# A change to a kernel

A Trainium2 kernel in Tile for eight cores. Each change is traced through the code before it is run; then its result is given, and at the end why.

## The inputs

From the reference program:

~~~python
D_MODEL = 1024
BATCH = 1
SEQ = 2048
DEPTH = 1
N_MIXERS = 2
HEAD_DIM = 64
MIX_WIDTH = 3 * D_MODEL // 4
MEM_WIDTH = D_MODEL - MIX_WIDTH
MEM_HEADS = 4
MEM_HEAD_DIM = MEM_WIDTH // MEM_HEADS
MEM_TOKENS = 256
RWKV_HEADS = MIX_WIDTH // HEAD_DIM
DECAY_LORA = 64
ICLR_LORA = 64
GATE_LORA = 128
RWKV_COLS = 3 * MIX_WIDTH + DECAY_LORA + ICLR_LORA + GATE_LORA
RWKV_IN = RWKV_COLS + MEM_WIDTH
DIFF_HEADS = MIX_WIDTH // (2 * HEAD_DIM)
DIFF_IN = 3 * MIX_WIDTH + MEM_WIDTH
D_FF = 4 * D_MODEL
N_RWKV_LAYERS = (DEPTH + N_MIXERS - 1) // N_MIXERS
N_DIFF_LAYERS = DEPTH // N_MIXERS
Q_BLOCK = 128
RMS_EPS = 1e-6
GN_EPS = 64e-5
kernel_name = "rwkv7_diffattn_alibi_memxattn_hybrid"
~~~

The reference program's inputs, by name, type and shape, before any split over the cores:

~~~text
x: bfloat16 [1, 2048, 1024]
mem: bfloat16 [1, 256, 1024]
norm_mix_g: bfloat16 [1, 1024]
norm_ffn_g: bfloat16 [1, 1024]
w_out: bfloat16 [1, 1024, 1024]
w_ff1: bfloat16 [1, 1024, 4096]
w_ff2: bfloat16 [1, 4096, 1024]
mem_norm_g: bfloat16 [1024]
w_mem_kv: bfloat16 [1024, 512]
mem_q_norm_g: bfloat16 [1, 64]
mem_k_norm_g: bfloat16 [1, 64]
rw_in: bfloat16 [1, 1024, 2816]
rw_mu: bfloat16 [1, 2560]
rw_w0: bfloat16 [1, 768]
rw_w2: bfloat16 [1, 64, 768]
rw_a0: bfloat16 [1, 768]
rw_a2: bfloat16 [1, 64, 768]
rw_g2: bfloat16 [1, 128, 768]
rw_k_k: bfloat16 [1, 768]
rw_k_a: bfloat16 [1, 768]
rw_r_k: bfloat16 [1, 12, 64]
rw_lnx_g: bfloat16 [1, 768]
rw_lnx_b: bfloat16 [1, 768]
df_in: bfloat16 [0, 1024, 2560]
df_q_norm_g: bfloat16 [0, 2, 64]
df_k_norm_g: bfloat16 [0, 2, 64]
df_lq1: bfloat16 [0, 64]
df_lk1: bfloat16 [0, 64]
df_lq2: bfloat16 [0, 64]
df_lk2: bfloat16 [0, 64]
df_subln_g: bfloat16 [0, 128]
~~~

## The kernel

This version passes the check below.

~~~python
import numpy as np
import ml_dtypes
import concourse.bass as bass
from concourse import mybir
BF = mybir.dt.bfloat16
F32 = mybir.dt.float32
A = mybir.AluOpType
AF = mybir.ActivationFunctionType
AX = mybir.AxisListType
P = 128
CW = float(np.exp(-0.5))
GROUPS = [list(range(8))]
def input_shard_spec():
    return {}
def _const_table():
    p = np.arange(128)
    q = p % 64
    c64 = np.arange(64)
    cols = []
    pos = {}
    def add(name, arr):
        pos[name] = (sum(a.shape[1] for a in cols), arr.shape[1])
        cols.append(arr.astype(np.float32))
    add("ident", np.eye(128))
    add("bones", (p[:, None] // 64) == (p[None, :] // 64))
    add("cmat", np.eye(128) - ((p[:, None] // 64) == (p[None, :] // 64)) / 64.0)
    i2 = q[:, None] == c64[None, :]
    add("i2", i2)
    st = q[:, None] < c64[None, :]
    inc = q[:, None] <= c64[None, :]
    low = q[:, None] > c64[None, :]
    add("mbt", np.concatenate([-1.0 * st, 1.0 * inc], axis=1))
    add("mkt", np.concatenate([1.0 * st, 1.0 * inc], axis=1))
    add("mab", -1.0 * low)
    def lev(m):
        return ((q[:, None] // m) % 2 == 1) & ((c64[None, :] // m) == (q[:, None] // m) - 1)
    l1 = lev(1)
    l1t = ((c64[None, :] // 1) % 2 == 1) & ((q[:, None]) == c64[None, :] - 1)
    add("m1", np.concatenate([l1, l1t], axis=1))
    add("mlev", np.concatenate([i2 | (((c64[None, :] // m) % 2 == 1) & ((q[:, None] // m) == (c64[None, :] // m) - 1)) for m in (2, 4, 8, 16, 32)], axis=1))
    rs = np.ones((128, 64))
    rs[:, 0] = 0.0
    add("reset", rs)
    add("ones", np.ones((128, 128)))
    return np.concatenate(cols, axis=1).astype(ml_dtypes.bfloat16), pos
class _Op:
    __slots__ = ("eng", "fn", "cost", "lat", "dma", "preds", "succs", "pri", "bonus", "ready", "left", "keep")
class _Program:
    def __init__(self, ap_type):
        self.ap_type = ap_type
        self.ops = []
        self.mem = {}
        self.spans = {}
        self.last = None
    def span(self, ap):
        if ap.symbolic:
            return (3, -1)
        key = (ap.offset, ap.ap, mybir.dt.size(ap.dtype))
        if key not in self.spans:
            (ps, pn), free = ap.ap[0], ap.ap[1:]
            p0, off = divmod(ap.offset, ps)
            idx = np.array([off])
            for st, n in free:
                idx = np.unique((idx[:, None] + st * np.arange(n)[None, :]).ravel())
            bits = 0
            for b in np.unique(idx * key[2] // 4):
                bits |= 1 << int(b)
            half = (1 if p0 < 64 else 0) | (2 if p0 + pn > 64 else 0)
            self.spans[key] = (half, bits)
        return self.spans[key]
    def add(self, eng, fn, outs, reads, cost, lat=0.0, dma=0, after=(), bonus=0.0, behind=()):
        o = _Op()
        o.eng, o.cost, o.lat, o.dma, o.bonus, o.succs = eng, cost, lat, dma, bonus, []
        i = len(self.ops)
        preds = {}
        if eng == "PE" and self.last == (i - 1, outs[0].tensor.name) and self.ops[-1].cost + cost < 0.45:
            o = self.ops[-1]
            i -= 1
            preds = o.preds
            o.fn, o.cost = o.fn + [fn], o.cost + cost
        else:
            self.ops.append(o)
            o.fn, o.preds = [fn], preds
        self.last = (i, outs[0].tensor.name) if eng == "PE" else None
        def edge(j, raw):
            if j == i:
                return
            p = self.ops[j]
            if p.eng == eng and not p.dma and not p.lat:
                d = 0.1 if raw and eng != "PE" else 0.0
            else:
                d = 0.17
            preds[j] = max(preds.get(j, 0.0), d)
        for aps, w in ((reads, False), (outs, True)):
            for ap in aps:
                if str(ap.space) == "DRAM":
                    continue
                h, b = self.span(ap)
                log = self.mem.setdefault(ap.tensor.name, [])
                keep = []
                for ent in log:
                    j, eh, eb, ew = ent
                    if (eh & h) and (eb & b) and j != i:
                        if w or ew:
                            edge(j, ew and not w)
                        if w and (eh | h) == h and (b == -1 or (eb | b) == b):
                            continue
                    keep.append(ent)
                keep.append((i, h, b, w))
                self.mem[ap.tensor.name] = keep
        for j in after:
            edge(j, False)
        for j in behind:
            preds.setdefault(j, -1.0)
        return i
    def schedule(self):
        ops = self.ops
        for i, o in enumerate(ops):
            o.left, o.ready = len(o.preds), 0.0
            for j in o.preds:
                ops[j].succs.append(i)
        for i in range(len(ops) - 1, -1, -1):
            o = ops[i]
            o.pri = max([ops[q].pri + ops[q].preds[i] for q in o.succs], default=0.0) + o.cost + o.lat
        free = {}
        ready = {}
        dma_free = 0.0
        flight = []
        for i, o in enumerate(ops):
            free[o.eng] = 0.0
            if not o.left:
                ready.setdefault(o.eng, []).append(i)
        order = []
        while True:
            best = None
            for e, lst in ready.items():
                if lst:
                    t = max(free[e], min(ops[i].ready for i in lst))
                    if best is None or t < best[0]:
                        best = (t, e)
            if best is None:
                break
            t, e = best
            i = max((i for i in ready[e] if ops[i].ready <= t + 1e-9), key=lambda i: (ops[i].pri + ops[i].bonus, -i))
            ready[e].remove(i)
            o = ops[i]
            end = t + o.cost
            free[e] = end
            done = end + o.lat
            if o.dma:
                if e != "Pool":
                    if len(flight) >= 8:
                        end = free[e] = max(end, flight[-8])
                dma_free = max(dma_free, end + 1.0) + o.dma / 330e3
                done = dma_free + 1.6
                if e != "Pool":
                    flight.append(done)
            order.append((t, i))
            for q in o.succs:
                c = ops[q]
                c.ready = max(c.ready, done + c.preds[i] if c.preds[i] >= 0 else end)
                c.left -= 1
                if not c.left:
                    ready.setdefault(c.eng, []).append(q)
        assert len(order) == len(ops)
        return order
class _Engine:
    def __init__(self, prog, name, real):
        self.prog, self.name, self.real = prog, name, real
    def __getattr__(self, m):
        prog, name, real = self.prog, self.name, getattr(self.real, m)
        def call(*args, after=(), bonus=0.0, behind=(), **kw):
            vals = list(args) + list(kw.values())
            aps = [v for v in vals if isinstance(v, prog.ap_type)]
            fn = lambda: real(*args, **kw)
            if not aps:
                return prog.add(name, fn, [], [], 1.3, after=after, bonus=bonus)
            out = kw["out"] if "out" in kw else aps[0]
            outs = [out] + ([kw["accum_out"]] if kw.get("accum_out") is not None else [])
            reads = [v for v in aps if all(v is not o for o in outs)]
            if any(v is out for v in vals[1:]):
                reads.append(out)
            n = 1
            for d in out.shape[1:]:
                n *= d
            nb = n * out.shape[0] * mybir.dt.size(out.dtype)
            if m == "dma_start":
                return prog.add(name, fn, outs, reads, 0.45 if name == "Pool" else 0.06, dma=nb, after=after, bonus=bonus, behind=behind)
            for r in reads:
                k = 1
                for d in r.shape[1:]:
                    k *= d
                if name == "DVE":
                    n = max(n, k)
            slow = any(str(v.space) == "PSUM" or v.dtype == F32 for v in [out] + reads if v.shape[-1] > 1)
            if name == "PE":
                cost = max(n, 50) * 0.00053
                if reads[0].shape[0] == 64:
                    cost *= 0.5
            elif name == "ACT":
                cost = 0.06 + n * 0.00083 + (0.09 if len(reads) > 1 else 0.0) + (0.09 if len(outs) > 1 else 0.0)
            elif name == "Pool":
                cost = 0.13 + n * 0.0019
            elif m == "tensor_tensor_scan":
                cost = 0.06 + 2 * n / 960.0
            elif m == "scalar_tensor_tensor":
                cost = 0.12 + n / 960.0
            else:
                cost = 0.06 + n / (960.0 if slow else 1920.0)
            return prog.add(name, fn, outs, reads, cost, after=after, bonus=bonus)
        return call
class _Recorder:
    def __init__(self, prog, nc):
        self.tensor = _Engine(prog, "PE", nc.tensor)
        self.vector = _Engine(prog, "DVE", nc.vector)
        self.scalar = _Engine(prog, "ACT", nc.scalar)
        self.gpsimd = _Engine(prog, "Pool", nc.gpsimd)
        self.sync = _Engine(prog, "SP", nc.sync)
def kernel(tc, ins, outs):
    nc = tc.nc
    out = outs[0]
    TOK = 256
    NCH = 4
    NG = 3
    HS = (slice(0, 64), slice(64, 128))
    tab, pos = _const_table()
    tab_d = nc.inline_tensor(tab, name="ctab")
    flag_np = np.ones((8, 128), np.float32)
    flag_np[0, :] = 0.0
    flag_d = nc.inline_tensor(flag_np, name="cflag")
    cst_p = tc.sbuf_pool(name="cst", bufs=1)
    wts_p = tc.sbuf_pool(name="wts", bufs=1)
    ps_p = tc.psum_pool(name="ps", bufs=1)
    cst, wts, psp = cst_p.__enter__(), wts_p.__enter__(), ps_p.__enter__()
    grp_p = tc.sbuf_pool(name="grp", bufs=1)
    grp = grp_p.__enter__()
    pid_sp = nc.sync.partition_id()
    pid_v = nc.vector.partition_id()
    PB = {"z": 2, "c2": 1, "c3": 1, "x": 1, "c0": 1, "c1": 1, "m": 1}
    bank = {(t, i): psp.tile([P, 512], F32, name="bank_%s%d" % (t, i)) for t, n in PB.items() for i in range(n)}
    prog = _Program(type(bank["m", 0]))
    R = _Recorder(prog, nc)
    turn = {}
    def view(flat, shape, dt):
        n = 1
        for d in shape[1:]:
            n *= d
        if flat.dtype != dt:
            flat = flat.bitcast(dt)
        ap = flat[0:shape[0], 0:n]
        if len(shape) > 2:
            ax = "abcd"[:len(shape) - 1]
            ap = ap.rearrange("p (%s) -> p %s" % (" ".join(ax), " ".join(ax)), **{a: d for a, d in zip(ax, shape[1:])})
        return ap
    def rotate(tag, n):
        i = turn.get(tag, 0)
        turn[tag] = i + 1
        return i % n
    def ps(shape, dt=F32, name="ps", tag="m"):
        return view(bank[tag, rotate("ps" + tag, PB[tag])], shape, dt)
    SHARE = {}
    for names, tag, n in (
        ("sw lnk lny", "f2", 2), ("rbm", "rbm", 1),
        ("xsq memt memT whi", "t4", 4), ("ev", "ev", 2), ("k", "k", 2), ("r", "r", 2), ("v", "v", 3),
        ("pr pT lnm xh wpr", "t2", 3),
        ("kr y", "kr", 2), ("sq ysq sqm rn rry", "sq", 3), ("g", "g", 1),
    ):
        for nm in names.split():
            SHARE[nm] = (tag, n)
    own = {}
    def G(name, shape, dt=BF, bufs=2, at=None):
        tag, bufs = SHARE.get(name, (name, bufs))
        i = rotate(tag, bufs) if at is None else at
        if (tag, i) not in own:
            n = mybir.dt.size(dt)
            for d in shape[1:]:
                n *= d
            own[tag, i] = grp.tile([P, 2064 if tag == "t4" else n // 2], BF, name="%s_%d" % (tag, i))
        return view(own[tag, i], shape, dt)
    def W(name, at, shape):
        if ("w", at) not in own:
            own["w", at] = wts.tile([P, 2048], BF, name="w_%d" % at)
        return view(own["w", at], shape, BF)
    pre = {}
    def act(stage, *args, **kw):
        return R.scalar.activation(*args, after=() if stage is None else (pre[stage],), **kw)
    x_in = ins["x"][0]
    pre["ln0"] = R.scalar.preload_act_table_set("natural_log_exp_and_others")
    xt = [cst.tile([P, 1024], BF, name="x%d" % a) for a in range(2)]
    xh = G("xh", (2, 1024))
    first = []
    R.vector.memset(xh[:], 0.0)
    ct = cst.tile([P, tab.shape[1]], BF, name="ct")
    R.scalar.dma_start(out=ct[:], in_=tab_d[:, :])
    for a in range(2):
        R.sync.dma_start(out=xt[a][:], in_=x_in[bass.ds(pid_sp * TOK + a * 128, 128), :], bonus=1e4)
    xblk = x_in.rearrange("(b p) d -> b p d", p=128)
    R.sync.dma_start(out=xh[0:1, :], in_=xblk[bass.ds((pid_sp * 2 + 15) % 16, 1), 127, :])
    def C(name):
        o, n = pos[name]
        return ct[:, o:o + n]
    ident = C("ident")
    i2 = C("i2")
    vpos = {}
    vt = [cst.tile([P, 128], BF, name="vt%d" % i) for i in range(2)]
    nrow = [0, 0]
    for i in range(2):
        R.vector.memset(vt[i][:], 0.0)
    def vload(i, name, ap, n, eng):
        vpos[name] = (i, nrow[i])
        j = eng.dma_start(out=vt[i][nrow[i]:nrow[i] + n, :], in_=ap, bonus=5e3)
        if i == 0:
            first.append(j)
        nrow[i] += n
    r128 = lambda ap: ap.rearrange("(j p) -> j p", p=128)
    vload(0, "gmix", r128(ins["norm_mix_g"][0]), 8, R.sync)
    vload(0, "mu", r128(ins["rw_mu"][0]), 20, R.sync)
    vload(0, "w0", r128(ins["rw_w0"][0]), 6, R.sync)
    vload(0, "a0", r128(ins["rw_a0"][0]), 6, R.sync)
    vload(0, "kk", r128(ins["rw_k_k"][0]), 6, R.sync)
    vload(0, "ka", r128(ins["rw_k_a"][0]), 6, R.sync)
    fl = cst.tile([P, 1], F32, name="fl")
    R.sync.dma_start(out=fl[:], in_=flag_d[bass.ds(pid_sp, 1), :].rearrange("a p -> p a"))
    vload(1, "rk", ins["rw_r_k"][0].rearrange("(j two) d -> j (two d)", two=2), 6, R.gpsimd)
    vload(1, "lg", r128(ins["rw_lnx_g"][0]), 6, R.gpsimd)
    vload(1, "lb", r128(ins["rw_lnx_b"][0]), 6, R.gpsimd)
    vload(1, "gffn", r128(ins["norm_ffn_g"][0]), 8, R.gpsimd)
    vload(1, "gmem", r128(ins["mem_norm_g"]), 8, R.gpsimd)
    for m, src in (("mq", "mem_q_norm_g"), ("mk", "mem_k_norm_g")):
        vpos[m] = (1, nrow[1])
        for hh in range(2):
            R.gpsimd.dma_start(out=vt[1][nrow[1]:nrow[1] + 1, hh * 64:hh * 64 + 64], in_=ins[src][0:1, :])
        nrow[1] += 1
    rw = ins["rw_in"][0].rearrange("(k p) c -> p k c", p=128)
    rwt = {}
    SLOT = {9: 0, 3: 1, 0: 2, 6: 3, 10: 4, 4: 6, 1: 7, 7: 0, 5: 1, 2: 2, 8: 3}
    def load_rw(g):
        t = W("rw", SLOT[g], [P, 8, 256])
        R.sync.dma_start(out=t[:], in_=rw[:, :, g * 256:g * 256 + 256], bonus=2e3 if g == 9 else 0.0, behind=first)
        rwt[g] = t
    load_rw(9)
    w2t = cst.tile([P, 768], BF, name="w2a2")
    R.sync.dma_start(out=w2t[0:64, :], in_=ins["rw_w2"][0], bonus=1e3, behind=first)
    R.sync.dma_start(out=w2t[64:128, :], in_=ins["rw_a2"][0], bonus=1e3, behind=first)
    g2t = cst.tile([P, 768], BF, name="g2")
    for g in (3, 0, 6):
        load_rw(g)
    load_rw(10)
    wkv = ins["w_mem_kv"].rearrange("(k p) c -> p k c", p=128)
    wkvt = []
    def load_kv(g):
        t = W("wkv", (5, 6)[g], [P, 8, 256])
        R.sync.dma_start(out=t[:], in_=wkv[:, :, g * 256:g * 256 + 256], behind=first)
        wkvt.append(t)
    load_kv(0)
    for g in (4, 1):
        load_rw(g)
    memt = G("memt", (P, 2, 1024), at=0)
    R.sync.dma_start(out=memt[:], in_=ins["mem"][0].rearrange("(a p) d -> p a d", p=128), behind=first)
    R.sync.dma_start(out=g2t[:], in_=ins["rw_g2"][0], behind=first)
    wov = ins["w_out"][0].rearrange("(g b p) c -> g p b c", b=2, p=128)
    wot = [None] * 4
    def load_wo(g):
        t = W("wo", (0, 1, 2, 7)[g], [P, 2, 1024])
        R.sync.dma_start(out=t[:], in_=wov[g])
        wot[g] = t
    vec = [None, None]
    def load_vec(i):
        pv = ps([P, nrow[i]], BF, name="pv", tag="z")
        R.tensor.transpose(pv[:], vt[i][0:nrow[i], :], ident[0:nrow[i], 0:nrow[i]])
        v = cst.tile([P, nrow[i]], F32, name="vec%d" % i)
        R.vector.tensor_copy(v[:], pv[:])
        vec[i] = v
    def Vr(name, n):
        i, c = vpos[name]
        return vec[i][:, c:c + n]
    def V(name, j):
        i, c = vpos[name]
        return vec[i][:, c + j:c + j + 1]
    eps = cst.tile([P, 3], F32, name="eps")
    R.gpsimd.memset(eps[:, 0:1], 1e-6)
    R.gpsimd.memset(eps[:, 1:2], 64e-5)
    R.gpsimd.memset(eps[:, 2:3], float(15.0 * np.log(2.0)))
    rz = cst.tile([P, 512], BF, name="rz")
    R.gpsimd.tensor_copy(rz[:].rearrange("p (a b) -> p a b", a=8), C("reset")[:, None, :].to_broadcast([P, 8, 64]))
    wz = cst.tile([P, 256], BF, name="wz")
    R.vector.memset(wz[:], 0.0)
    def warm(n):
        pw_ = ps([P, 256], name="pwarm", tag="x")
        for i in range(2 * n):
            R.tensor.matmul(pw_[:], lhsT=wz[:, 0:128], rhs=wz[:], start=True, stop=True)
    def transpose_raw(dst, src, eng):
        rows = src.shape[0]
        pt = ps([P, 8, rows], BF, name="ptr", tag="z")
        for k in range(8):
            R.tensor.transpose(pt[:, k, :], src[:, k * 128:k * 128 + 128], ident[0:rows, 0:rows])
        if eng is nc.scalar:
            R.scalar.copy(dst, pt[:])
        else:
            R.vector.tensor_copy(dst, pt[:])
    def rstd_bcast(rb, src, n, stage):
        sq = G("xsq", (P, 8, n), at=0)
        R.vector.tensor_tensor(sq[:], src, src, A.mult)
        pm = ps([P, n], name="pms", tag="z")
        for k in range(8):
            R.tensor.matmul(pm[:], lhsT=C("ones"), rhs=sq[:, k, :], start=(k == 0), stop=(k == 7))
        act(stage, rb, pm[:], AF.Ln, bias=eps[:, 0:1], scale=1.0 / 1024)
        return act(stage, rb, rb, AF.Exp, scale=-0.5)
    xT = cst.tile([P, 8, 258], BF, name="xT")
    hT = cst.tile([P, 8, 258], BF, name="hT")
    rb = cst.tile([P, 258], F32, name="rb")
    warm(8)
    transpose_raw(xT[:, :, 2:130], xt[0][:], nc.scalar)
    transpose_raw(xT[:, :, 130:258], xt[1][:], nc.vector)
    xhT = cst.tile([P, 8, 2], BF, name="xhT")
    transpose_raw(xhT[:], xh[:], nc.vector)
    R.gpsimd.tensor_copy(xT[:, :, 1:2], xhT[:, :, 0:1])
    sqx = G("xsq", (P, 8, 258), at=1)
    pm = ps([P, 257], name="pms", tag="z")
    for sl in (slice(130, 258), slice(1, 130)):
        R.vector.tensor_tensor(sqx[:, :, sl], xT[:, :, sl], xT[:, :, sl], A.mult)
    for sl in (slice(130, 258), slice(1, 130)):
        for k in range(8):
            R.tensor.matmul(pm[:, sl.start - 1:sl.stop - 1], lhsT=C("ones"), rhs=sqx[:, k, sl], start=(k == 0), stop=(k == 7))
    act("ln0", rb[:, 1:258], pm[:], AF.Ln, bias=eps[:, 0:1], scale=1.0 / 1024)
    last_exp = act("ln0", rb[:, 1:258], rb[:, 1:258], AF.Exp, scale=-0.5)
    warm(6)
    load_vec(0)
    oka = cst.tile([P, 6], F32, name="oka")
    R.vector.tensor_scalar(oka[:], Vr("ka", 6), -1.0, 1.0, A.mult, A.add)
    omu = cst.tile([P, 20], F32, name="omu")
    R.vector.tensor_scalar(omu[:], Vr("mu", 20), -1.0, 1.0, A.mult, A.add)
    R.vector.tensor_tensor(rb[:, 1:2], rb[:, 1:2], fl[:], A.mult)
    for k in range(8):
        R.vector.scalar_tensor_tensor(hT[:, k, 1:258], xT[:, k, 1:258], V("gmix", k), rb[:, 1:258], A.mult, A.mult)
    def split_weights(w, gname, at):
        hi = G("whi", (P, 8, 256), at=at)
        for k4 in range(4):
            pr = G("wpr", (P, 2, 256), F32)
            ks = slice(k4 * 2, k4 * 2 + 2)
            R.gpsimd.tensor_tensor(pr[:], w[:, ks, :], Vr(gname, 8)[:, ks][:, :, None].to_broadcast([P, 2, 256]), A.mult)
            R.scalar.copy(hi[:, ks, :], pr[:])
            R.gpsimd.tensor_tensor(w[:, ks, :], pr[:], hi[:, ks, :], A.subtract)
        return hi, w
    def proj(ctile, dst):
        pz = ps([P, 257], name="pz", tag="z")
        w = rwt[ctile // 2]
        o = (ctile % 2) * 128
        for k in range(8):
            R.tensor.matmul(pz[:], lhsT=w[:, k, o:o + 128], rhs=hT[:, k, 1:258], start=(k == 0), stop=(k == 7))
        tmp = G("sh", (P, TOK), bufs=3)
        act(None, tmp[:], pz[:, 0:TOK], AF.Copy, scale=V("mu", ctile))
        R.vector.scalar_tensor_tensor(dst, pz[:, 1:257], omu[:, ctile:ctile + 1], tmp[:], A.mult, A.add)
    lo = cst.tile([P, 2, TOK], BF, name="lora")
    for i in range(2):
        proj(18 + i, lo[:, i, :])
    load_rw(7)
    f8 = lambda t: t[:].rearrange("p j (c t) -> p (j c) t", c=NCH)
    f1 = lambda t: t[:].rearrange("p a b -> p (a b)")
    SH = (P, 2, TOK)
    SU = (P, 8, 64)
    D = [dict() for _ in range(NG)]
    def projs(g):
        k_, r_, v_ = G("k", SH), G("r", SH), G("v", SH)
        for i in range(2):
            proj(6 + 2 * g + i, k_[:, i, :])
        for i in range(2):
            proj(2 * g + i, r_[:, i, :])
        for i in range(2):
            proj(12 + 2 * g + i, v_[:, i, :])
        D[g].update(k=k_, r=r_, v=v_)
    projs(0)
    for g in (5, 2, 8):
        load_rw(g)
    pre["sig"] = R.scalar.preload_act_table_set("sigmoid_and_others", after=(last_exp,))
    sigs = []
    sigs.append(act("sig", lo[0:64, 0, :], lo[0:64, 0, :], AF.Tanh))
    css, as_ = [], []
    for g in range(NG):
        pw = ps([P, 2, TOK], name="pw", tag=("c0", "c1", "c2")[g])
        pw2 = ps([P, 2, TOK], name="pw2", tag=("c3", "m", "x")[g])
        for i in range(2):
            j = 2 * g + i
            R.tensor.matmul(pw[:, i, :], lhsT=w2t[0:64, j * 128:j * 128 + 128], rhs=lo[0:64, 0, :], start=True, stop=True)
        for i in range(2):
            j = 2 * g + i
            R.tensor.matmul(pw2[:, i, :], lhsT=w2t[64:128, j * 128:j * 128 + 128], rhs=lo[64:128, 0, :], start=True, stop=True)
        sw = G("sw", (P, 2, TOK), F32)
        a_ = G("a", (P, 2, TOK), bufs=3)
        for i in range(2):
            sigs.append(act("sig", sw[:, i, :], pw[:, i, :], AF.Sigmoid, bias=V("w0", 2 * g + i)))
        for i in range(2):
            sigs.append(act("sig", a_[:, i, :], pw2[:, i, :], AF.Sigmoid, bias=V("a0", 2 * g + i)))
        cs = G("cs", (P, 2, TOK), F32, bufs=3)
        R.vector.tensor_tensor_scan(cs[:].rearrange("p a b -> p (a b)"), rz[:], sw[:].rearrange("p a b -> p (a b)"), 0.0, A.mult, A.add)
        css.append(cs)
        as_.append(a_)
    sigs.append(act("sig", lo[:, 1, :], lo[:, 1, :], AF.Sigmoid))
    pre["ln1"] = R.scalar.preload_act_table_set("natural_log_exp_and_others", after=sigs)
    def prep(g):
        d = D[g]
        k_, r_, v_ = d["k"], d["r"], d["v"]
        cs, a_ = css[g], as_[g]
        Ew = G("Ew", (P, 8, 66))
        R.gpsimd.memset(Ew[:, :, 0:2], 1.0)
        act("ln1", Ew[:, :, 2:66], f8(cs), AF.Exp, scale=-CW)
        Ei = G("Ei", SU)
        act("ln1", Ei[:], f8(cs), AF.Exp, scale=CW)
        kr = G("kr", SH)
        for i in range(2):
            R.vector.tensor_scalar(kr[:, i, :], k_[:, i, :], V("kk", 2 * g + i), None, A.mult)
        sq = G("sq", SH)
        R.vector.tensor_tensor(sq[:], kr[:], kr[:], A.mult)
        pss = ps([P, 512], name="pss", tag="z")
        R.tensor.matmul(pss[:], lhsT=C("bones"), rhs=f1(sq), start=True, stop=True)
        lnk = G("lnk", (P, 512), F32)
        R.vector.tensor_scalar(lnk[:], pss[:], 1e-24, float(2.0 ** 30), A.max, A.mult)
        act("ln1", lnk[:], lnk[:], AF.Ln)
        rn = G("rn", SH)
        pre["mema"] = act("ln1", f1(rn), lnk[:], AF.Exp, scale=-0.5, bias=eps[:, 2:3])
        kk = kr
        R.vector.tensor_tensor(kk[:], kr[:], rn[:], A.mult)
        AR = G("AR", (P, 8, 2, 64), bufs=3)
        R.vector.tensor_tensor(AR[:, :, 0, :], f8(kk), Ew[:, :, 1:65], A.mult)
        Bt = G("Bt", SU, bufs=3)
        kka = Bt[:].rearrange("p (j c) t -> p j (c t)", j=2)
        R.vector.tensor_tensor(kka, kk[:], a_[:], A.mult)
        R.vector.tensor_tensor(Bt[:], Bt[:], Ei[:], A.mult)
        R.vector.tensor_tensor(AR[:, :, 1, :], f8(r_), Ew[:, :, 2:66], A.mult)
        for i in range(2):
            j = 2 * g + i
            R.vector.tensor_scalar(a_[:, i, :], a_[:, i, :], V("ka", j), oka[:, j:j + 1], A.mult, A.add)
        kp = k_
        R.vector.tensor_tensor(kp[:], k_[:], a_[:], A.mult)
        Kt = G("Kt", SU, bufs=3)
        R.vector.tensor_tensor(Kt[:], f8(kp), Ei[:], A.mult)
        wc = G("wc", (P, 8), F32)
        R.gpsimd.tensor_copy(wc[:], Ew[:, :, 65])
        dW = G("dW", SU, bufs=3)
        R.gpsimd.tensor_tensor(dW[:], i2[:, None, :].to_broadcast([P, 8, 64]), wc[:, :, None].to_broadcast([P, 8, 64]), A.mult)
        rk = G("rkp", SH)
        pre["memp"] = R.gpsimd.tensor_tensor(rk[:], r_[:], kp[:], A.mult)
        d.update(AR=AR, Bt=Bt, Kt=Kt, dW=dW, rk=rk)
    ml = C("mlev").rearrange("p (a b) -> p a b", a=5)
    def scan(g):
        d = D[g]
        AR, Bt, Kt, dW, v_ = (d[n] for n in ("AR", "Bt", "Kt", "dW", "v"))
        vu = f8(v_)
        X3s, RKs, TMs, UU = [], [], [], []
        for jj in range(2):
            us = [4 * jj + c for c in range(4)]
            X3, RK, TM = G("X3%d" % ((2 * g + jj) % 4), (P, 4, 3, 64), bufs=1), G("RK%d" % ((2 * g + jj) % 4), (P, 4, 2, 64), bufs=1), G("TM%d" % ((2 * g + jj) % 4), (P, 4, 5, 64), bufs=1)
            p1 = ps([P, 4, 128], name="p1", tag="c%d" % ((2 * g + jj) % 4))
            for i, u in enumerate(us):
                for h in HS:
                    R.tensor.matmul(p1[h, i, :], lhsT=Bt[h, u, :], rhs=AR[h, u, :, :], start=True, stop=True)
            R.vector.tensor_tensor(X3[:, :, 1:3, :].rearrange("p a b c -> p a (b c)"), p1[:], C("mbt")[:, None, :].to_broadcast([P, 4, 128]), A.mult)
            p3 = ps([P, 4, 64], name="p3", tag="c%d" % ((2 * g + jj) % 4))
            for i, u in enumerate(us):
                for h in HS:
                    R.tensor.matmul(p3[h, i, :], lhsT=AR[h, u, 0, :], rhs=Bt[h, u, :], start=True, stop=True)
            R.vector.tensor_tensor(X3[:, :, 0, :], p3[:], C("mab")[:, None, :].to_broadcast([P, 4, 64]), A.mult)
            p2 = ps([P, 4, 128], name="p2", tag="c%d" % ((2 * g + jj) % 4))
            for i, u in enumerate(us):
                for h in HS:
                    R.tensor.matmul(p2[h, i, :], lhsT=Kt[h, u, :], rhs=AR[h, u, :, :], start=True, stop=True)
            R.vector.tensor_tensor(RK[:].rearrange("p a b c -> p a (b c)"), p2[:], C("mkt")[:, None, :].to_broadcast([P, 4, 128]), A.mult)
            pt = ps([P, 4, 2, 64], BF, name="pt", tag="c%d" % ((2 * g + jj) % 4))
            for i, u in enumerate(us):
                for m, src in enumerate((AR[:, u, 0, :], vu[:, u, :])):
                    for h in HS:
                        R.tensor.transpose(pt[h, i, m, :], src[h, :], i2[h, :])
            R.scalar.copy(TM[:, :, 1:3, :], pt[:])
            ptb = ps([P, 4, 2, 64], name="ptb", tag="x")
            for i, u in enumerate(us):
                for m, src in enumerate((Bt, Kt)):
                    for h in HS:
                        R.tensor.matmul(ptb[h, i, m, :], lhsT=src[h, u, :], rhs=dW[h, u, :], start=True, stop=True)
            R.scalar.copy(TM[:, :, 3:5, :], ptb[:])
            p4 = ps([P, 4, 64], name="p4", tag="c%d" % ((2 * g + jj) % 4))
            for i in range(4):
                for h in HS:
                    R.tensor.matmul(p4[h, i, :], lhsT=RK[h, i, 0, :], rhs=TM[h, i, 2, :], start=True, stop=True)
            R.scalar.copy(TM[:, :, 0, :], p4[:])
            X3s.append(X3); RKs.append(RK); TMs.append(TM)
        DD, XI = [], []
        for jj in range(2):
            dd = G("dd%d" % ((2 * g + jj) % 4), (P, 4, 2, 64), bufs=2)
            m1 = C("m1").rearrange("p (a b) -> p a b", a=2)[:, None].to_broadcast([P, 4, 2, 64])
            R.vector.tensor_tensor(dd[:], X3s[jj][:, :, 0:2, :], m1, A.mult)
            R.vector.tensor_tensor(dd[:].rearrange("p a b c -> p (a b) c"), dd[:].rearrange("p a b c -> p (a b) c"), i2[:, None, :].to_broadcast([P, 8, 64]), A.add)
            DD.append(dd)
            xi = G("xi%d" % ((2 * g + jj) % 4), (P, 4, 64), bufs=1)
            R.gpsimd.tensor_tensor(xi[:], X3s[jj][:, :, 0, :], i2[:, None, :].to_broadcast([P, 4, 64]), A.add)
            XI.append(xi)
        for l in range(5):
            for jj in range(2):
                cur = DD[jj]
                ck = (2 * g + jj) % 4
                pf = ps([P, 4, 64], name="pf", tag="c%d" % ck)
                for i in range(4):
                    for h in HS:
                        R.tensor.matmul(pf[h, i, :], lhsT=XI[jj][h, i, :], rhs=cur[h, i, 1, :], start=True, stop=True)
                F = G("F%d" % ck, (P, 4, 64), bufs=1)
                R.vector.tensor_tensor(F[:], pf[:], ml[:, l][:, None, :].to_broadcast([P, 4, 64]), A.mult)
                pd = ps([P, 4, 2, 64], name="pd", tag="c%d" % ck)
                dd = G("dd%d" % ck, (P, 4, 2, 64), bufs=2)
                for i in range(4):
                    for h in HS:
                        if l < 4:
                            R.tensor.matmul(pd[h, i, 0, :], lhsT=F[h, i, :], rhs=cur[h, i, 0, :], start=True, stop=True)
                        R.tensor.matmul(pd[h, i, 1, :], lhsT=cur[h, i, 0, :], rhs=F[h, i, :], start=True, stop=True)
                if l < 4:
                    R.scalar.copy(dd[:], pd[:])
                else:
                    act(None, dd[:, :, 1, :], pd[:, :, 1, :], AF.Copy, scale=-1.0)
                DD[jj] = dd
        Rg, PT = G("Rg", SU, bufs=3), G("PT", SU)
        for jj in range(2):
            pu = ps([P, 4, 128], name="pu", tag="c%d" % ((2 * g + jj) % 4))
            for i in range(4):
                for h in HS:
                    R.tensor.matmul(pu[h, i, :], lhsT=DD[jj][h, i, 1, :], rhs=TMs[jj][h, i, 0:2, :], start=True, stop=True)
            U = G("U%d" % ((2 * g + jj) % 4), (P, 4, 2, 64), bufs=1)
            pre["mem"] = R.scalar.copy(U[:].rearrange("p a b c -> p a (b c)"), pu[:])
            UU.append(U)
            prp = ps([P, 2, 4, 64], name="prp", tag="c%d" % ((2 * g + jj) % 4))
            for i in range(4):
                u = 4 * jj + i
                for h in HS:
                    R.tensor.matmul(prp[h, 1, i, :], lhsT=U[h, i, 1, :], rhs=TMs[jj][h, i, 3, :], start=True, stop=True)
                    R.tensor.matmul(prp[h, 0, i, :], lhsT=U[h, i, 1, :], rhs=X3s[jj][h, i, 2, :], start=True, stop=True)
            R.vector.tensor_tensor(PT[:, 4 * jj:4 * jj + 4, :], prp[:, 1], dW[:, 4 * jj:4 * jj + 4, :], A.add)
            R.vector.tensor_tensor(Rg[:, 4 * jj:4 * jj + 4, :], prp[:, 0], AR[:, 4 * jj:4 * jj + 4, 1, :], A.add)
        E = G("E", (P, 3, 2, 2, 64))
        mine = G("mine", (P, 2, 2, 64))
        for c in range(4):
            pe = ps([P, 2, 128], name="pe", tag="c%d" % (2 * g % 4))
            for jj in range(2):
                u = 4 * jj + c
                TM, U = TMs[jj], UU[jj]
                for h in HS:
                    if c == 0:
                        R.tensor.matmul(pe[h, jj, :], lhsT=TM[h, c, 3, :], rhs=U[h, c, :, :], start=True, stop=False)
                        R.tensor.matmul(pe[h, jj, 0:64], lhsT=TM[h, c, 4, :], rhs=TM[h, c, 2, :], start=False, stop=False)
                        R.tensor.matmul(pe[h, jj, 64:128], lhsT=dW[h, u, :], rhs=i2[h, :], start=False, stop=True)
                        continue
                    R.tensor.matmul(pe[h, jj, 0:64], lhsT=TM[h, c, 3, :], rhs=U[h, c, 0, :], start=True, stop=False)
                    R.tensor.matmul(pe[h, jj, 0:64], lhsT=TM[h, c, 4, :], rhs=TM[h, c, 2, :], start=False, stop=False)
                    R.tensor.matmul(pe[h, jj, 0:64], lhsT=PT[h, u, :], rhs=E[h, c - 1, jj, 0, :], start=False, stop=True)
                    if c < 3:
                        R.tensor.matmul(pe[h, jj, 64:128], lhsT=PT[h, u, :], rhs=E[h, c - 1, jj, 1, :], start=True, stop=True)
                    else:
                        R.tensor.matmul(pe[h, jj, 64:128], lhsT=E[h, c - 1, jj, 1, :], rhs=PT[h, u, :], start=True, stop=True)
            dst = (E[:, c] if c < 3 else mine[:]).rearrange("p a b c -> p a (b c)")
            if c % 2:
                R.vector.tensor_copy(dst, pe[:])
            else:
                R.scalar.copy(dst, pe[:])
        d.update(mine=mine, E=E, Rg=Rg, X3s=X3s, RKs=RKs, TMs=TMs, UU=UU)
    def exchange(g):
        d = D[g]
        mine = d["mine"]
        ev = G("ev", (P, 8, 256), bufs=3)
        def send():
            with tc.collective(replica_groups=GROUPS, shared_outs=[ev[:]], sems=1) as cc:
                (recv,) = cc.sems
                cc.remote_dma_broadcast_einops(ev[:], mine[:].rearrange("p a b c -> p (a b c)"), remote_sem=recv, repeat="R p f -> S p R f")
                cc.wait_inc(recv, 16, acquire=[ev[:]])
        prog.add("Pool", send, [ev[:]], [mine[:]], 0.06, lat=3.3)
        d["ev"] = ev
    def gate(g):
        d = D[g]
        g_, gl, bvg = G("g", SH), G("gl", SH, bufs=3), G("bvg", SH, bufs=3)
        pgt = ps([P, 2, TOK], name="pgt")
        for i in range(2):
            j = 2 * g + i
            R.tensor.matmul(pgt[:, i, :], lhsT=g2t[:, j * 128:j * 128 + 128], rhs=lo[:, 1, :], start=True, stop=True)
        R.scalar.copy(g_[:], pgt[:])
        for i in range(2):
            act(None, gl[:, i, :], pgt[:, i, :], AF.Copy, scale=V("lg", 2 * g + i))
        pb = ps([P, 2, TOK], name="pb")
        for i in range(2):
            R.tensor.matmul(pb[:, i, :], lhsT=rkb[:, 2 * g + i, :], rhs=d["rk"][:, i, :], start=True, stop=True)
        R.vector.tensor_tensor(bvg[:], pb[:], d["v"][:], A.mult)
        for i in range(2):
            R.vector.scalar_tensor_tensor(bvg[:, i, :], bvg[:, i, :], V("lb", 2 * g + i), g_[:, i, :], A.add, A.mult)
        d.update(gl=gl, bvg=bvg)
    def local_out(g):
        d = D[g]
        E, Rg = d["E"], d["Rg"]
        Gm = G("Gm", (P, 2, 3, 64), bufs=3)
        pg = ps([P, 2, 3, 64], name="pg")
        for jj in range(2):
            for c in range(1, 4):
                for h in HS:
                    R.tensor.matmul(pg[h, jj, c - 1, :], lhsT=E[h, c - 1, jj, 1, :], rhs=Rg[h, 4 * jj + c, :], start=True, stop=True)
        R.scalar.copy(Gm[:], pg[:])
        Yl = G("Yl", SU, bufs=3)
        for jj in range(2):
            py = ps([P, 4, 64], name="py")
            for c in range(4):
                u = 4 * jj + c
                for h in HS:
                    R.tensor.matmul(py[h, c, :], lhsT=d["UU"][jj][h, c, 0, :], rhs=d["X3s"][jj][h, c, 2, :], start=True, stop=False)
                    if c:
                        R.tensor.matmul(py[h, c, :], lhsT=E[h, c - 1, jj, 0, :], rhs=Rg[h, u, :], start=False, stop=False)
                    R.tensor.matmul(py[h, c, :], lhsT=d["TMs"][jj][h, c, 2, :], rhs=d["RKs"][jj][h, c, 1, :], start=False, stop=True)
            R.scalar.copy(Yl[:, 4 * jj:4 * jj + 4, :], py[:])
        d.update(Gm=Gm, Yl=Yl)
    mix = cst.tile([P, 8, TOK], BF, name="mix")
    def chain(g):
        d = D[g]
        ev = d["ev"]
        Xall = G("Xall", (P, 8, 128), bufs=1)
        R.gpsimd.memset(Xall[:, 0, :], 0.0)
        for t in range(7):
            e = ev[:, t, :].rearrange("p (j b k) -> p j b k", j=2, b=2)
            dst = Xall[:, t + 1, :].rearrange("p (j k) -> p j k", j=2)
            if t == 0:
                R.vector.tensor_copy(dst, e[:, :, 0, :])
                continue
            px = ps([P, 2, 64], name="px", tag="x" if g < 2 else "c%d" % (t % 2))
            for jj in range(2):
                for h in HS:
                    R.tensor.matmul(px[h, jj, :], lhsT=e[h, jj, 1, :], rhs=Xall[h, t, jj * 64:jj * 64 + 64], start=True, stop=True)
            R.vector.tensor_tensor(dst, px[:], e[:, :, 0, :], A.add)
        xin = G("xin", (P, 128))
        R.vector.tensor_copy(xin[:], Xall[:, bass.ds(pid_v, 1), :].rearrange("p a b -> p (a b)"))
        py = ps([P, 2, 4, 64], name="pyx", tag="x" if g < 2 else "c2")
        for jj in range(2):
            for h in HS:
                R.tensor.matmul(py[h, jj, 0, :], lhsT=xin[h, jj * 64:jj * 64 + 64], rhs=d["Rg"][h, 4 * jj, :], start=True, stop=True)
                R.tensor.matmul(py[h, jj, 1:4, :], lhsT=xin[h, jj * 64:jj * 64 + 64], rhs=d["Gm"][h, jj, :, :], start=True, stop=True)
        y = G("y", (P, 512))
        R.vector.tensor_tensor(y[:], py[:].rearrange("p a b c -> p (a b c)"), f1(d["Yl"]), A.add)
        pc = ps([P, 512], name="pc", tag="x" if g < 2 else "c3")
        R.tensor.matmul(pc[:], lhsT=C("cmat"), rhs=y[:], start=True, stop=True)
        sq = G("ysq", (P, 512))
        R.scalar.activation(sq[:], pc[:], AF.Square)
        pvr = ps([P, 512], name="pvr", tag="z" if g < 2 else "c2")
        R.tensor.matmul(pvr[:], lhsT=C("bones"), rhs=sq[:], start=True, stop=True)
        ln = G("lny", (P, 512), F32)
        act("ln1", ln[:], pvr[:], AF.Ln, bias=eps[:, 1:2], scale=1.0 / 64)
        rr = G("rry", (P, 512))
        act("ln1", rr[:], ln[:], AF.Exp, scale=-0.5)
        R.vector.tensor_tensor(rr[:], rr[:], f1(d["gl"]), A.mult)
        R.vector.tensor_tensor(y[:], pc[:], rr[:], A.mult)
        R.vector.tensor_tensor(mix[:, 2 * g:2 * g + 2, :].rearrange("p a b -> p (a b)"), y[:], f1(d["bvg"]), A.add)
    kmem = cst.tile([P, 2, 256], F32, name="kmem")
    vmem = cst.tile([P, 2, 256], BF, name="vmem")
    qn = cst.tile([P, 2, TOK], F32, name="qn")
    def qk_proj(dst, ws, src, scale, gname):
        pk = ps([P, 2, 256], name="pk")
        for c in range(2):
            for k in range(8):
                for i in range(2):
                    R.tensor.matmul(pk[:, c, :], lhsT=ws[i][:, k, c * 128:c * 128 + 128], rhs=src(k), start=(k == 0 and i == 0), stop=(k == 7 and i == 1))
        R.vector.tensor_tensor(dst[:], pk[:], scale[:, None, :].to_broadcast([P, 2, 256]), A.mult)
        kf = dst[:].rearrange("p a b -> p (a b)")
        sq = G("sqm", (P, 512))
        R.scalar.activation(sq[:], kf, AF.Square)
        pq = ps([P, 512], name="pq")
        R.tensor.matmul(pq[:], lhsT=C("bones"), rhs=sq[:], start=True, stop=True)
        ln = G("lnm", (P, 512), F32, bufs=1)
        act("ln1", ln[:], pq[:], AF.Ln, bias=eps[:, 0:1], scale=1.0 / 64)
        act("ln1", ln[:], ln[:], AF.Exp, scale=-0.5)
        R.vector.scalar_tensor_tensor(kf, kf, V(gname, 0), ln[:], A.mult, A.mult)
    M = {}
    def mem_norm():
        memT = G("memT", (P, 8, 256), at=1)
        for a in range(2):
            transpose_raw(memT[:, :, a * 128:a * 128 + 128], memt[:, a, :], nc.scalar)
        rbm = G("rbm", (P, 256), F32)
        rstd_bcast(rbm[:], memT[:], 256, "ln1")
        M.update(memT=memT, rbm=rbm)
    def mem_k():
        memT = M["memT"]
        qk_proj(kmem, M["klo"], lambda k: memT[:, k, :], M["rbm"], "mk")
    def mem_v():
        memT, rbm = M["memT"], M["rbm"]
        for k in range(8):
            R.vector.scalar_tensor_tensor(memT[:, k, :], memT[:, k, :], V("gmem", k), rbm[:], A.mult, A.mult)
        pvv = ps([P, 2, 256], name="pvv")
        for a in range(2):
            for k in range(8):
                R.tensor.matmul(pvv[:, a, :], lhsT=memT[:, k, a * 128:a * 128 + 128], rhs=wkvt[1][:, k, :], start=(k == 0), stop=(k == 7))
        R.scalar.copy(vmem[:], pvv[:])
    def mem_attn():
        for a in range(2):
            ts = slice(a * 128, a * 128 + 128)
            pr = G("pr", (P, 4, 256), bufs=1)
            sums = G("sums", (P, 4), F32)
            for hp in range(2):
                h = HS[hp]
                psc = ps([P, 2, 256], name="psc", tag="z")
                for c in range(2):
                    R.tensor.matmul(psc[:, c, :], lhsT=qn[h, c, ts], rhs=kmem[h, c, :], start=True, stop=True)
                mx = G("mx", (P, 2), F32)
                R.vector.reduce_max(mx[:], psc[:], axis=AX.X)
                R.vector.tensor_scalar(mx[:], mx[:], -0.125, None, A.mult)
                for c in range(2):
                    act("ln1", pr[:, 2 * c + hp, :], psc[:, c, :], AF.Exp, bias=mx[:, c:c + 1], scale=0.125, accum_out=sums[:, 2 * c + hp:2 * c + hp + 1])
            rs = G("rs", (P, 4), F32)
            R.vector.reciprocal(rs[:], sums[:])
            for hd in range(4):
                R.vector.tensor_scalar(pr[:, hd, :], pr[:, hd, :], rs[:, hd:hd + 1], None, A.mult)
            ptp = ps([P, 8, 128], BF, name="ptp", tag="z")
            for hd in range(4):
                for m in range(2):
                    R.tensor.transpose(ptp[:, hd * 2 + m, :], pr[:, hd, m * 128:m * 128 + 128], ident)
            pT = G("pT", (P, 8, 128), bufs=1)
            R.scalar.copy(pT[:], ptp[:])
            po = ps([P, 2, 128], name="po", tag="z")
            for hd in range(4):
                o = HS[hd % 2]
                for m in range(2):
                    R.tensor.matmul(po[o, hd // 2, :], lhsT=vmem[:, m, hd * 64:hd * 64 + 64], rhs=pT[:, hd * 2 + m, :], start=(m == 0), stop=(m == 1))
            R.scalar.copy(mix[:, 6:8, ts], po[:])
    prep(0)
    projs(1)
    load_kv(1)
    load_wo(3)
    load_wo(0)
    load_vec(1)
    rkb = cst.tile([P, 6, 128], BF, name="rkb")
    for j in range(6):
        R.gpsimd.tensor_scalar(rkb[:, j, :], C("bones"), V("rk", j), None, A.mult)
    scan(0)
    gate(0)
    prep(1)
    projs(2)
    load_wo(1)
    load_wo(2)
    exchange(0)
    qlo = split_weights(rwt[10], "gmix", 2)
    qk_proj(qn, qlo, lambda k: xT[:, k, 2:258], rb[:, 2:258], "mq")
    scan(1)
    gate(1)
    local_out(0)
    prep(2)
    exchange(1)
    mem_norm()
    M["klo"] = split_weights(wkvt[0], "gmem", 2)
    mem_k()
    mem_v()
    chain(0)
    scan(2)
    gate(2)
    exchange(2)
    local_out(1)
    chain(1)
    mem_attn()
    local_out(2)
    chain(2)
    rst = cst.tile([P, 2], F32, name="rst")
    ss = cst.tile([P, 4], F32, name="ss")
    h2T = hT
    pos_ = {}
    korder = [6, 7, 0, 1, 2, 3, 4, 5]
    for a in range(2):
        for n in range(2):
            po = ps([P, 512], name="pwo", tag=("z", "z", "m", "x")[2 * a + n])
            pos_[a, n] = po
            for k in korder[:6]:
                R.tensor.matmul(po[:], lhsT=mix[:, k, a * 128:a * 128 + 128], rhs=wot[k // 2][:, k % 2, n * 512:n * 512 + 512], start=(k == 6), stop=False)
    for a in range(2):
        x2 = xt[a]
        for n in range(2):
            po = pos_[a, n]
            for k in korder[6:]:
                R.tensor.matmul(po[:], lhsT=mix[:, k, a * 128:a * 128 + 128], rhs=wot[k // 2][:, k % 2, n * 512:n * 512 + 512], start=False, stop=(k == 5))
            R.vector.tensor_tensor(x2[:, n * 512:n * 512 + 512], po[:], x2[:, n * 512:n * 512 + 512], A.add)
    for a in range(2):
        x2 = xt[a]
        for n in range(2):
            ks = range(4 * n, 4 * n + 4)
            pt = ps([P, 4, 128], BF, name="pth", tag="c%d" % (2 * n + a))
            for k in ks:
                R.tensor.transpose(pt[:, k - 4 * n, :], x2[:, k * 128:k * 128 + 128], ident)
            if n == 0:
                for k in ks:
                    act(None, h2T[:, k, 2 + a * 128:130 + a * 128], pt[:, k, :], AF.Copy, scale=V("gffn", k))
            else:
                R.vector.tensor_tensor(h2T[:, 4:8, 2 + a * 128:130 + a * 128], pt[:], Vr("gffn", 8)[:, 4:8, None].to_broadcast([P, 4, 128]), A.mult)
    f1v = ins["w_ff1"][0].rearrange("(k p) c -> p k c", p=128)
    ff1t = []
    def load_ff1(g, eng):
        t = W("ff", (3, 4, 5, 6, 7, 0, 1, 2)[g % 8], [P, 8, 256])
        eng.dma_start(out=t[:], in_=f1v[:, :, g * 256:g * 256 + 256])
        ff1t.append(t)
    for g in range(8):
        load_ff1(g, R.sync)
    ET = mybir.EngineType
    with tc.manual_schedule(engines={ET.PE, ET.Activation, ET.DVE, ET.Pool, ET.SP}):
        sched = prog.schedule()
        print("PLAN", sched[-1][0])
        busy = {}
        for t, i in sched:
            o = prog.ops[i]
            k = (o.eng, int(t // 10)); busy[k] = busy.get(k, 0) + o.cost
        for e in ("PE", "DVE", "ACT", "Pool", "SP"):
            print("PLAN", e, [round(10 * busy.get((e, b), 0)) for b in range(18)])
        for _, i in sched:
            for f in prog.ops[i].fn:
                f()
    grp_p.__exit__(None, None, None)
    fin_p = tc.sbuf_pool(name="fin", bufs=1)
    fin = fin_p.__enter__()
    f2v = ins["w_ff2"][0].rearrange("(g b p) c -> g p b c", b=8, p=128)
    ff2t = {}
    def load_ff2(i):
        q, b = divmod(i, 4)
        t = fin.tile([P, 8, 256], BF, name="ffb%d_%d" % (q, b))
        nc.sync.dma_start(out=t[:], in_=f2v[b, :, :, q * 256:q * 256 + 256])
        ff2t[q, b] = t
    sp = tc.manual_schedule(engines={ET.SP})
    sp.__enter__()
    for i in range(3):
        load_ff2(i)
    for a in range(2):
        junk = fin.tile([P, 1024], BF, tag="junk", name="junk")
        nc.scalar.activation(junk[:], xt[a][:], AF.Square, accum_out=ss[:, a:a + 1])
        nc.scalar.activation(ss[:, 2 + a:3 + a], ss[:, a:a + 1], AF.Ln, bias=eps[:, 0:1], scale=1.0 / 1024)
        nc.scalar.activation(rst[:, a:a + 1], ss[:, 2 + a:3 + a], AF.Exp, scale=-1.0)
    uT = fin.tile([P, 32, TOK], BF, name="uT")
    for b in range(16):
        pu = ps([P, 2, TOK], name="pf1", tag="c%d" % (b % 4))
        for i in range(2):
            for k in range(8):
                nc.tensor.matmul(pu[:, i, :], lhsT=ff1t[b][:, k, i * 128:i * 128 + 128], rhs=h2T[:, k, 2:258], start=(k == 0), stop=(k == 7))
        if b < 8:
            load_ff1(b + 8, nc.sync)
        if b < 13:
            load_ff2(b + 3)
        rl = fin.tile([P, 512], BF, tag="rl", name="rl", bufs=3)
        nc.scalar.activation(rl[:], pu[:].rearrange("p a b -> p (a b)"), AF.Relu)
        nc.vector.tensor_tensor(uT[:, 2 * b:2 * b + 2, :].rearrange("p a b -> p (a b)"), rl[:], rl[:], A.mult)
    sp.__exit__(None, None, None)
    ov = out[0].rearrange("(r a p) d -> p r a d", a=2, p=128)
    for q, toks in enumerate(((0, 1), (0, 1), (0, 1), (0,), (1,))):
        n = len(toks)
        c0 = 256 * min(q, 3)
        yo = fin.tile([P, n, 256], BF, name="yo%d" % q)
        acc = {a: ps([P, 256], name="pf2_%d" % a, tag=("z", ("m", "c0")[a])[q % 2]) for a in toks}
        for f in range(32):
            for a in toks:
                nc.tensor.matmul(acc[a][:], lhsT=uT[:, f, a * 128:a * 128 + 128], rhs=ff2t[min(q, 3), f // 8][:, f % 8, :], start=(f == 0), stop=(f == 31))
        for i, a in enumerate(toks):
            nc.vector.scalar_tensor_tensor(yo[:, i, :], acc[a][:], rst[:, a:a + 1], xt[a][:, c0:c0 + 256], A.mult, A.add)
        gat = fin.tile([P, 8, 256 * n], BF, tag="gat%d" % n, name="gat", bufs=2)
        with tc.collective(replica_groups=GROUPS, shared_outs=[gat[:]], sems=1) as cc:
            (recv,) = cc.sems
            cc.remote_dma_broadcast_einops(gat[:], yo[:].rearrange("p a b -> p (a b)"), remote_sem=recv, repeat="R p f -> S p R f")
            cc.wait_inc(recv, 16, acquire=[gat[:]])
        for i, a in enumerate(toks):
            (nc.sync if a == 0 else nc.scalar).dma_start(out=ov[:, :, a, c0:c0 + 256], in_=gat[:, :, i * 256:i * 256 + 256])
    fin_p.__exit__(None, None, None)
    ps_p.__exit__(None, None, None)
    wts_p.__exit__(None, None, None)
    cst_p.__exit__(None, None, None)
~~~

## The check

Each version is built for the chip and then run in the instruction-level simulator with its race detector on. The run must end, and the outputs must be finite and agree with the reference within bounds. A version can fail by a data race, a semaphore race, a deadlock, NaN or inf, wrong values, a read of memory that it has not written, or a refusal by the build. The simulator fills memory that was never written with NaN and refuses most reads of bytes that still belong to an earlier tile. Tile gives a tile its slot at its first write; tiles of one tag take their slots in the order in which the code first writes them, while other ready work may be reordered; a deadlock over slots is found when the kernel is built.

## Change 1, to the kernel above

~~~diff
--- before.py
+++ after.py
@@ -127,7 +127,7 @@
         dma_free = 0.0
         flight = []
         for i, o in enumerate(ops):
-            free[o.eng] = 0.0
+            free[o.eng] = 1.0 if o.eng == "SP" else 0.0
             if not o.left:
                 ready.setdefault(o.eng, []).append(i)
         order = []
@@ -151,8 +151,8 @@
                 if e != "Pool":
                     if len(flight) >= 8:
                         end = free[e] = max(end, flight[-8])
-                dma_free = max(dma_free, end + 1.0) + o.dma / 330e3
-                done = dma_free + 1.6
+                dma_free = max(dma_free, end + 0.8) + o.dma / 330e3
+                done = dma_free + 1.2
                 if e != "Pool":
                     flight.append(done)
             order.append((t, i))
@@ -185,7 +185,7 @@
                 n *= d
             nb = n * out.shape[0] * mybir.dt.size(out.dtype)
             if m == "dma_start":
-                return prog.add(name, fn, outs, reads, 0.45 if name == "Pool" else 0.06, dma=nb, after=after, bonus=bonus, behind=behind)
+                return prog.add(name, fn, outs, reads, 0.45 if name == "Pool" else 0.38, dma=nb, after=after, bonus=bonus, behind=behind)
             for r in reads:
                 k = 1
                 for d in r.shape[1:]:
@@ -442,8 +442,8 @@
             R.scalar.copy(hi[:, ks, :], pr[:])
             R.gpsimd.tensor_tensor(w[:, ks, :], pr[:], hi[:, ks, :], A.subtract)
         return hi, w
-    def proj(ctile, dst):
-        pz = ps([P, 257], name="pz", tag="z")
+    def proj(ctile, dst, tag="z"):
+        pz = ps([P, 257], name="pz", tag=tag)
         w = rwt[ctile // 2]
         o = (ctile % 2) * 128
         for k in range(8):
@@ -462,12 +462,10 @@
     D = [dict() for _ in range(NG)]
     def projs(g):
         k_, r_, v_ = G("k", SH), G("r", SH), G("v", SH)
-        for i in range(2):
-            proj(6 + 2 * g + i, k_[:, i, :])
-        for i in range(2):
-            proj(2 * g + i, r_[:, i, :])
-        for i in range(2):
-            proj(12 + 2 * g + i, v_[:, i, :])
+        tags = ("z", "c0", "z", "c1", "m", "z") if g == 0 else ("z", "c2", "z", "c3", "m", "z") if g == 1 else ("z", "z", "z", "z", "z", "z")
+        for n, dst in enumerate((k_, r_, v_)):
+            for i in range(2):
+                proj((6, 0, 12)[n] + 2 * g + i, dst[:, i, :], tags[2 * n + i])
         D[g].update(k=k_, r=r_, v=v_)
     projs(0)
     for g in (5, 2, 8):
@@ -481,16 +479,14 @@
         pw2 = ps([P, 2, TOK], name="pw2", tag=("c3", "m", "x")[g])
         for i in range(2):
             j = 2 * g + i
-            R.tensor.matmul(pw[:, i, :], lhsT=w2t[0:64, j * 128:j * 128 + 128], rhs=lo[0:64, 0, :], start=True, stop=True)
-        for i in range(2):
-            j = 2 * g + i
-            R.tensor.matmul(pw2[:, i, :], lhsT=w2t[64:128, j * 128:j * 128 + 128], rhs=lo[64:128, 0, :], start=True, stop=True)
+            for pp, h, vn in ((pw, HS[0], "w0"), (pw2, HS[1], "a0")):
+                row = vpos[vn][1] + j
+                R.tensor.matmul(pp[:, i, :], lhsT=w2t[h, j * 128:j * 128 + 128], rhs=lo[h, 0, :], start=True, stop=False)
+                R.tensor.matmul(pp[:, i, :], lhsT=vt[0][0:nrow[0], :], rhs=ident[0:nrow[0], row:row + 1].to_broadcast([nrow[0], TOK]), start=False, stop=True)
         sw = G("sw", (P, 2, TOK), F32)
         a_ = G("a", (P, 2, TOK), bufs=3)
-        for i in range(2):
-            sigs.append(act("sig", sw[:, i, :], pw[:, i, :], AF.Sigmoid, bias=V("w0", 2 * g + i)))
-        for i in range(2):
-            sigs.append(act("sig", a_[:, i, :], pw2[:, i, :], AF.Sigmoid, bias=V("a0", 2 * g + i)))
+        sigs.append(act("sig", sw[:], pw[:], AF.Sigmoid))
+        sigs.append(act("sig", a_[:], pw2[:], AF.Sigmoid))
         cs = G("cs", (P, 2, TOK), F32, bufs=3)
         R.vector.tensor_tensor_scan(cs[:].rearrange("p a b -> p (a b)"), rz[:], sw[:].rearrange("p a b -> p (a b)"), 0.0, A.mult, A.add)
         css.append(cs)
~~~

### Trace

1. The diff, hunk by hunk.
 - `free[o.eng]` starts at 1.0 for SP. This is planner state only.
 - The planner's DMA latency becomes 0.8 and 1.2.
 - A planned HWDGE `dma_start` costs 0.38 instead of 0.06.
 - `proj` takes a PSUM tag.
 - `projs` gives `pz` banks z, c0, z, c1, m, z for g=0; z, c2, z, c3, m, z for g=1; only z for g=2.
 - The LoRA block adds a bias matmul after each product in `pw` (c0, c1, c2) and `pw2` (c3, m, x), reading `vt[0]` and `ident`.
 - Four biased sigmoids per group become two unbiased ones.

2. The planner numbers. Do they allow a cyclic or unordered issue? `schedule` releases an op only at `c.left == 0`, and the `order` list is emitted through Tile, which generates the semaphores. The costs pick among ready ops and drop no predecessor. A changed order stays topological, and the group buffers are distinct tiles, so no slot wait appears. The three collective sends keep their order through their data chains on Pool. This closes.

3. Tags in `projs`. Each list has six entries, and `tags[2 * n + i]` reaches index 5. The base `(6, 0, 12)[n] + 2 * g + i` gives 6, 7, 0, 1, 12, 13 for g=0, the old columns; g=1 gives 8, 9, 2, 3, 14, 15. `pz` is 257 fp32, 1028 bytes of a 2048-byte bank. No new bank is allocated.

4. Can another group's start flag land inside a `pz` accumulation? One matmul is planned at 257*0.00053 = 0.136, so eight split into ops of 3, 3 and 2, and a foreign op in the same bank could fall between them.
 - c0 and c1 after `projs(0)`: `pw` half 0 covers columns 0-255 and half 1 covers 256-511. `pz` covers 0-256, so both halves overlap it and get edges.
 - m: `pw2` for g=1 overlaps in the same way.
 - In `projs(1)`, c2 follows `pw(2)` and c3 follows `pw2(0)`, again overlapping both halves.
 - Afterwards `scan(1)` writes `p1` in c2 and c3. Its eight matmuls cost 0.034 each and merge into one op that includes columns 0-127, so the whole op waits.
 - m is next used by `pgt`, whose two matmuls (0.272) also merge.
 The overlap closes all of these.

5. Bias contents. `nrow[0]` is 8+20+6+6+6+6 = 52. `vpos["w0"][1]` is 28 and `vpos["a0"][1]` is 34. For g=0, i=0 the rows are 28 and 34; for g=2, i=1 they are 33 and 39. The product is the sum over k of vt[k,p] * ident[k,row], which is vt[row,p], for all 256 tokens. All 52 rows are loaded by `vload(0, ...)` before this point, and `ct` is loaded too; both reads are recorded. The unused rows are multiplied by zero and are finite. The old `vec[0]` held the same bf16 values widened, so the sigmoid argument agrees up to rounding.

6. Flags in `pw`. For i=0: start=True, then the bias with start=False. For i=1: start=True clears the bits of the whole bank, but half 0 is already complete. Could the planner move half 1 between the two matmuls of half 0? Their costs are 0.068 and 0.136, sum 0.204, below 0.45, with one tensor name and consecutive indices, so they form one op. The pair stays adjacent.

7. Operands. lhsT is [52,128] and rhs [52,256], both bf16 and both starting at partition 0. The output is [128,256] fp32 inside one bank. The zero-step free dimension of rhs is an ordinary access pattern. `sw[:]` and `pw[:]` are both (128,2,256). The two sigmoids still use `pre["sig"]`, and both are appended to `sigs`, so the later table load follows them.

8. Row tiles. In `pw` both matmuls contract from partition 0: 0-63, then 0-51. These use the same rows of the array. In `pw2` the first is `lhsT=w2t[h, ...]` with h = 64:128, so row groups 2 and 3. The bias uses `vt[0][0:nrow[0], :]`, partitions 0-51, row groups 0 and 1. Both write all 128 partitions and the same 256 columns of one bank (c3 for g=0, m for g=1, x for g=2). Do they stand apart in time? Step 6 makes them adjacent, and their row groups are disjoint, so the array can run them together. The Trainium skill's PSUM page says that two TensorE writes from different row tiles of one tiling mode into one bank × quadrant raise a collision, at four or more fp32 columns with an error. Here there are 256 columns.

9. Does anything order that pair? Both are TensorE instructions, for which Tile gives queue order only; it names different row tiles in one bank as the exception to its bank safety. No reader or other engine stands between them. In-order starts and ends, which the skill's TensorE page reports, do not remove overlap: it gives starts about 4 ns apart for different row groups.

10. Is the pattern already in the passing code? The scan matmuls use row half h with output half h, so they land in different quadrants, as in `p1[h, i, :]`. `psc` uses a row half over all 128 output partitions, but alternates between the two z banks per `hp`. The old `pw` and `pw2` kept row halves 0-63 and 64-127 in separate banks. The new pair in `pw2` is the first with both row tiles in the same quadrants of one bank.

11. Weighing. Values, planner order, bank sharing and operand contents close. The remaining exposure is the `pw2` pair, present for every g and i on every schedule, first met at g=0 in bank c3. If the detector treats TensorE as one ordered queue, the values come out right and the run ends clean. If it applies the row-tile rule by bank × quadrant, it reports a PSUM bank conflict. The forecast leans narrowly to the conflict.

Verdict before the run: it fails with a data race (chance of passing: 44 in 100).

### Result

The version failed with a data race.

~~~text
concourse.bass_interp.WorkerRaceCondition: Worker process crashed during simulation: 1 (exit code 1), 2 (exit code 1), 3 (exit code 1), 4 (exit code 1), 5 (exit code 1), 6 (exit code 1), 7 (exit code 1), 8 (exit code 1)
Worker 1 raised bass_rust.PsumBankConflict: PSUM bank conflict (core 0): PE WRITE(bank_c30_113) and the earlier PE WRITE(bank_c30_113) both use PSUM bank 3, partitions 0-31, and nothing orders them: the earlier instruction is PE instruction #302 and engine PE is only synchronized with PE instructions through #268. PSUM collision: two Tensor Engine matmuls from different row tiles (stationary operands at SBUF partitions 64 and 0, tiling mode 64x128) write the same PSUM bank quadrant (partitions 0-127 and 0-127) without ordering. The PE array runs different row tiles of one tiling mode concurren [cut]
Prior Instruction I-518 :  PE Matmult out=[dt.float32@bank_c30_113_set:[[512, 128], [1, 256]]] in=[dt.bfloat16@lora_147_set+32768:[[512, 64], [1, 256]], dt.bfloat16@w2a2_126_set+49152:[[768, 64], [1, 128]]] start_tensor_calc=True stop_tensor_calc=False tile_size=(64, 128) tile_position=(64, 0) ldweights=False  layer=timed_kernel
Current Instruction I-519 :  PE Matmult out=[dt.float32@bank_c30_113_set:[[512, 128], [1, 256]]] in=[dt.bfloat16@ct_121_set+34:[[1408, 52], [0, 256]], dt.bfloat16@vt0_122_set:[[128, 52], [1, 128]]] start_tensor_calc=False stop_tensor_calc=True tile_size=(64, 128) tile_position=(0, 0) ldweights=False  layer=timed_kernel
Prior Instruction Traceback:
File "kernel.py", line 902, in kernel
f()
File "kernel.py", line 175, in <lambda>
fn = lambda: real(*args, **kw)
~~~

## Trying a fix

Steps 8 to 10 found this. I-518 is the `pw2` product at tile_position (64, 0), I-519 its bias at (0, 0), both into `bank_c30_113`. The bias can contract over the product's row half, with the `a0` rows of `vt[0]` from partition 64.

~~~diff
--- before.py
+++ after.py
@@ -317,4 +317,5 @@
     vload(0, "mu", r128(ins["rw_mu"][0]), 20, R.sync)
     vload(0, "w0", r128(ins["rw_w0"][0]), 6, R.sync)
+    nrow[0] = 64
     vload(0, "a0", r128(ins["rw_a0"][0]), 6, R.sync)
     vload(0, "kk", r128(ins["rw_k_k"][0]), 6, R.sync)
@@ -483,5 +484,5 @@
                 row = vpos[vn][1] + j
                 R.tensor.matmul(pp[:, i, :], lhsT=w2t[h, j * 128:j * 128 + 128], rhs=lo[h, 0, :], start=True, stop=False)
-                R.tensor.matmul(pp[:, i, :], lhsT=vt[0][0:nrow[0], :], rhs=ident[0:nrow[0], row:row + 1].to_broadcast([nrow[0], TOK]), start=False, stop=True)
+                R.tensor.matmul(pp[:, i, :], lhsT=vt[0][h, :], rhs=ident[h, row:row + 1].to_broadcast([64, TOK]), start=False, stop=True)
         sw = G("sw", (P, 2, TOK), F32)
         a_ = G("a", (P, 2, TOK), bufs=3)
~~~

Each pair now shares one row tile: `w0` rows 28-33 in half 0-63, `a0` rows 64-69 in half 64-127. Gap rows 52-63 are zero from the memset. `nrow[0]` becomes 82, so `vec0` grows by 120 bytes per partition, which fits by count. `kk` and `ka` follow through `vpos`. Each planned pair costs 0.136 and stays one op. The remaining risk is a fault in the changed issue order that the first report hid. Chance of passing: 85 in 100.

The patched version passed the check.

The run confirms that moving the `a0` rows to partition 64 and contracting each bias over `h` cures the fault; the patched version was not run on a chip. The merged sigmoids, the bias matmuls and the planner numbers all stay. It gives up only the compact layout: `vec[0]` carries thirty unused columns, 34-63, and both bias contractions widen from 52 to 64 rows. The note before the run misplaces the gap: `w0` ends at row 33 and `a0` starts at row 64, so the gap rows are 34-63. They are zero from the memset, as are rows 82-127, which the contraction over half 64-127 also reads. No hunk was tested alone.

## Why change 1 failed

The deciding rule is on the skill's PSUM page: two TensorE writes from different row tiles of one tiling mode may not meet in one bank × quadrant, and Tile leaves such a pair in queue order only. Before the change, separate banks for `pw` and `pw2`, with the bias inside the ACTIVATE, protected these lines. The fault is one of the chip too: the skill reports error 1004 from four fp32 columns upward.

The trace in hindsight. Steps 8 and 9 decided it. Step 2 is false where it says the sends "keep their order through their data chains": `mine` and `ev` for g=0 and g=1 take different buffers, and `send` for g=1 reads nothing that the first one writes. Their order is the single plan, computed alike on every core; only g=2 reuses the first `ev` slot and so follows `chain(0)`. This did no harm. The result settles step 11's doubt about whether the detector treats TensorE as one ordered queue: it does not across row tiles. The pass of the patched version, which keeps the other hunks, bears out that values, planner order and bank sharing close.

To carry over. Where TensorE instructions write the same PSUM bank and a common quadrant with no wait between them, in one accumulation group or not, compare the start partitions and rounded row-tile heights of their stationary operands; program order on TensorE does not separate different row tiles of one tiling mode.
